# A change to a kernel

A Trainium2 kernel in Tile. Each change is traced through the code before it is run; then its result is given, and at the end why.

## The inputs

From the reference program:

~~~python
D_MODEL = 1024
BATCH = 1
SEQ = 256
DEPTH = 1
HEAD_DIM = 64
N_HEADS_FOX = 8
N_HEADS_MOBA = 8
FOX_WIDTH = N_HEADS_FOX * HEAD_DIM
MOBA_WIDTH = N_HEADS_MOBA * HEAD_DIM
MIX_WIDTH = FOX_WIDTH + MOBA_WIDTH
IN_WIDTH = 3 * FOX_WIDTH + 3 * MOBA_WIDTH + N_HEADS_FOX
Q_BLOCK = 128
MOBA_BLOCK = 256
MOBA_TOPK = 3
MOBA_Q_CHUNK = 64
NUM_BUCKETS = 32
MAX_DISTANCE = 128
N_EXPERTS = 32
TOP_K = 4
D_EXPERT = D_MODEL
SWIGLU_LIMIT = 7.0
SWIGLU_ALPHA = 1.702
EXPERT_ROW_BLOCK = 128
RMS_EPS = 1e-6
D_FF = 2816
F_GROUPS = 4
F_GROUP_CH = 128
F_WIDTH = F_GROUPS * F_GROUP_CH
DA_HEADS = 4
DA_HEAD_DIM = 64
DA_V_DIM = 2 * DA_HEAD_DIM
QK_WIDTH = DA_HEADS * 2 * DA_HEAD_DIM
V_WIDTH = DA_HEADS * DA_V_DIM
GATE_WIDTH = 2 * D_MODEL
IN_WIDTH_2 = F_WIDTH + 2 * QK_WIDTH + V_WIDTH + GATE_WIDTH
REL_BUCKETS = 32
REL_MAX_DIST = 128
NORM_EPS = 1e-6
SUBLN_EPS = 1e-5
_drawn_inputs = setup_inputs
def setup_inputs(seed=0):
    out = dict(first_inputs(seed))
    for name, value in second_inputs(seed + 1).items():
        if name != "x":
            out[name + "_2"] = value
    return out
def setup_inputs(seed=0):
    import zlib
    import numpy as np
    out = dict(_drawn_inputs(seed))
    spreads = {}
    factors = {'g_post_ffn': 3.39,
     'b_router': 2.841,
     'b_gate_up': 8.0,
     'b_down': 8.0,
     'ffn1_norm_2': 6.884,
     'mix_norm_2': 4.402,
     'lambda_q2_2': 37.52,
     'lambda_k2_2': 200.0,
     'subln_g_2': 179.325,
     'ffn2_norm_2': 29.562,
     'final_norm_2': 22.516,
     'rel_bias_2': 7.101,
     'lambda_k1_2': 4.118}
    for name, (base, spread) in spreads.items():
        noise = np.random.default_rng([zlib.crc32(name.encode()), seed]).standard_normal(out[name].shape)
        drawn = base * np.exp(spread * noise) if base else spread * noise
        out[name] = jnp.asarray(drawn.astype(out[name].dtype))
    for name, factor in factors.items():
        out[name] = (out[name] * factor).astype(out[name].dtype)
    return out
~~~

## The kernel

This version passes the check below. Parts that the changes do not touch are left out, as marked.

~~~python
import numpy as np
from contextlib import ExitStack
import concourse.bass as bass
import concourse.tile as tile
from concourse import mybir
import concourse._compat as _compat
def _quiet(msg, *args, **kwargs):
    pass
_compat.warn_once_per_call_stack = _quiet
_compat.log.warn_once_per_call_stack = _quiet
try:
    bass.log.warn_once_per_call_stack = _quiet
# ... lines 13 to 16 left out
BF = mybir.dt.bfloat16
# ... lines 18 to 22 left out
PSUM = bass.MemoryType.PSUM
AX = mybir.AxisListType
T, D, KD = 256, 1024, 8
NE, SL = 32, 64
# ... lines 27 to 39 left out
def _consts():
    p = np.arange(128)
    ident = np.eye(128)
# ... lines 43 to 50 left out
    c1 = np.concatenate([ident, ones, iota, sel3, sel4], axis=1).astype(np.float32)
# ... lines 52 to 78 left out
def build(tc, A, out, dbg=None):
# ... lines 80 to 83 left out
    keep = ctx.enter_context(tc.tile_pool(name="keep", bufs=1))
# ... lines 85 to 101 left out
    ident, ones, iota, sel3 = c1[:, 0:128], c1[:, 128:256], c1[:, 256:384], c1[:, 384:416]
    sel4 = c1[:, 416:424]
    def V(name, j=None):
        a, b = _V[name]
        return vecs[:, a:b] if j is None else vecs[:, a + j:a + j + 1]
# ... lines 107 to 109 left out
    for n, js in (("ada", (0,)), ("win", (0,)), ("ada", (1,)), ("win", (1,)), ("ada", (2, 3)), ("small", ()),
                  ("win", (2, 5)), ("bexp", ()), ("ada", (4,)), ("win", (3,)), ("ada", (5, 6)), ("win", (4,)),
                  ("ada", (7,)), ("wout", (0,)), ("ada", (8, 9)), ("wout", (1,)), ("ada", (10, 11))):
        for j in js:
# ... lines 114 to 118 left out
    for e in range(NE):
        for j in range(4):
            add(("gu", e, j), A["w_gate_up"][e, 256 * j:256 * j + 256, :].rearrange("(k p) f -> p k f", p=128))
        for j in range(2):
            add(("dn", e, j), A["w_down"][e, 512 * j:512 * j + 512, :].rearrange("(k p) f -> p k f", p=128))
    def plan_ffn(n):
        for c in range(11):
            add((n, "gu", c), A[n + "_gu"][c])
            if c % 2 == 0:
                k0 = 2 * c
                nk = min(4, NFF - k0)
                add((n, "dn", c // 2), A[n + "_wd"][128 * k0:128 * (k0 + nk), :].rearrange("(k p) f -> p k f", p=128),
# ... lines 131 to 142 left out
    tiles = {}
    state = {"issued": 0, "done": {}}
    first2 = index["ffn1", "gu", 0]
    last_e = index["gu", NE - 1, 0]
    second_e = index["dn", 1, 0]
    def fill():
        while state["issued"] < len(plan):
            i = state["issued"]
            key, src, cols, parts = plan[i]
            if src is None:
# ... lines 153 to 155 left out
            free = [(state["done"].get(c, 0) if c is not None else -1, r, n)
                    for r, rg in enumerate(rings[:1 if i >= first2 else 2 if i >= last_e else 4 if i >= second_e else 5])
                    for n, c in enumerate(rg["slots"]) if c is None or c in state["done"]]
            if not free:
                return
            _, r, n = min(free)
# ... lines 162 to 176 left out
    def chunk(key):
        return tiles[index[key]]
    def release(key):
        i = index[key]
        tiles.pop(i)
        state["done"][i] = len(state["done"])
        fill()
    def split(pool, src, shape, tag, bufs, pattern=None):
        hi = pool.tile(shape, F32R, name=tag + "h", bufs=bufs)
        lo = pool.tile(shape, F32R, name=tag + "l", bufs=bufs)
        nc.scalar.activation(hi, src, AF.Copy)
        nc.vector.tensor_tensor(lo, src, hi.bitcast(F32), op=OP.subtract)
        return hi, lo
    class Stream:
# ... lines 191 to 193 left out
        def _make(self, n, eng=None):
            while self.made < min(n, len(self.pieces)):
# ... lines 196 to 198 left out
                src = view(chunk(key) if key else None)
# ... lines 200 to 206 left out
                nc.scalar.activation(dh, src, AF.Copy)
                (eng or nc.vector).tensor_tensor(dl, src, dh.bitcast(F32), op=OP.subtract)
                if last:
                    release(key)
                self.t[self.made] = (hi, lo)
                self.made += 1
        def get(self):
            self._make(self.used + 1)
            self.used += 1
            return self.t.pop(self.used - 1)
        def ahead(self, n=None, eng=None):
            self._make(self.used + (self.bufs - 1 if n is None else n), eng)
# ... lines 219 to 247 left out
    pa = fa.enter_context(tc.tile_pool(name="pa", bufs=1, side="right"))
    fs = ExitStack()
    ps = fs.enter_context(tc.tile_pool(name="psa", bufs=2, space=PSUM))
# ... lines 251 to 277 left out
    for q in range(4):
        for key, cuts in ((("ada", q), (0, 2048, 3072, 4096)), (("win", 0), (1024 * q, 1024 * q + 1024)),
                          (("win", 1), (1024 * q, 1024 * q + 1024))):
            for a, b in zip(cuts, cuts[1:]):
                nc.sync.dma_start(chunk(key)[:, a:b], A[key[0]][key[1]][:, a:b])
# ... lines 283 to 292 left out
    def csb_half(c):
        p = ps.tile([128, 512], F32, name="mm")
        for i in range(4):
            nc.tensor.matmul(p[:, 128 * i:128 * i + 128], lhsT=sg[:, 4 * c + i:4 * c + i + 1].to_broadcast([128, 128]),
                             rhs=ident, start=True, stop=True, skip_group_check=True)
# ... lines 298 to 301 left out
    def ada_cols(j, i, col):
        w = chunk(("ada", j))[:, 2048 + 1024 * i:3072 + 1024 * i]
        nc.vector.tensor_tensor_reduce(out=w, in0=w, in1=csb, scale=1.0, scalar=0.0, op0=OP.mult, op1=OP.add,
                                       accum_out=mod[:, col:col + 1])
        if i == 1:
            release(("ada", j))
    ada_row = {}
    def ada_rows(j, r, tag="sc"):
        w = chunk(("ada", j))
# ... lines 311 to 316 left out
        if r == 0:
            ada_row[0] = pa.tile([128, 256], F32, name="row", bufs=1)
            nc.scalar.activation(ada_row[0], p, AF.Copy)
        else:
            nc.vector.tensor_add(ada_row[0], ada_row[0], p)
    def ada_sum(n, dst, b, row=None, tag="sc", bufs=2):
        row = ada_row.pop(0) if row is None else row
# ... lines 324 to 339 left out
    rs = rstd_of(pa, pss, D, 1e-6, newton)
# ... lines 341 to 350 left out
    first = [ps.tile([128, 2, T], F32, name="vv", bufs=2) for _ in range(2)]
    first += [ps.tile([128, 2, T], F32, name="mm") for _ in range(2)]
    def first_products(n, k):
        wh, wl = ws.get()
# ... lines 355 to 371 left out
    def high(k):
        ht[k] = pa.tile([128, T], F32, name="sq", bufs=3)
        nc.scalar.activation(ht[k], xr[:, k], AF.Identity, bias=mod[:, k:k + 1], scale=gm[:, k:k + 1])
        nc.scalar.activation(hh[:, k], ht[k], AF.Copy)
    def low(k):
        (nc.gpsimd if k else nc.vector).tensor_tensor(hl[:, k], ht.pop(k), hh[:, k].bitcast(F32), op=OP.subtract)
    def ahead(n):
        ws.ahead(min(n, 16 - ws.used))
    P = first_products
    seq = [(normed, k) for k in range(4)] + [(scale, 0), (shift, 0), (high, 0), (low, 0), (ahead, 1), (scale, 1),
                                             (high, 1), (low, 1), (ahead, 2)]
    seq += [(normed, k) for k in range(4, 8)] + [(ahead, 4), (P, 0, 0)]
    for q in range(4):
# ... lines 385 to 391 left out
        seq += [(P, 0, k + 1), (P, 1, k), (P, 1, k + 1), (ahead, 4)]
# ... lines 393 to 399 left out
    def moba_table():
# ... lines 401 to 407 left out
        nc.sync.dma_start(tbd[:, :, :].rearrange("p h c -> h p c"), tb[:, None, :].to_broadcast([8, 16, 384]))
# ... lines 409 to 413 left out
    def moba_mask(i):
        b = biasM[:, 2 * i:2 * i + 2]
        nc.gpsimd.tensor_tensor(b, b, mask[:, None, :].to_broadcast([128, 2, T]), op=OP.add)
# ... lines 417 to 422 left out
    def proj_tile(st, p, bh, bl, kk=KD, ahead=True):
        for h in range(kk // 4):
            wh, wl = st.get()
# ... lines 426 to 429 left out
            if ahead:
                st.ahead()
    def proj_tok(st, p, bh, bl, between=None):
        for k in range(KD):
            if between:
                between(k)
            wh, wl = st.get()
# ... lines 437 to 439 left out
            st.ahead()
        return p
    bg = keep.tile([128, 3072], BF, name="bg")
    def expert_bias(i):
        b = chunk(("bexp",)) if i < 8 else None
        s, r = zip(*((slice(384 * j, 384 * j + 384), rest[:, 384 * (j % 4):384 * (j % 4) + 384])
                     for j in (i, i - 1, i - 3)))
        if i < 8:
            nc.scalar.activation(bg[0:96, s[0]], b[0:96, s[0]], AF.Copy)
            nc.gpsimd.tensor_tensor(r[0][0:64], b[0:64, s[0]], bg[0:64, s[0]], op=OP.subtract)
        if 1 <= i < 9:
            nc.scalar.activation(bg[0:64, s[1]], r[1][0:64], AF.Copy)
            nc.gpsimd.tensor_tensor(r[1][0:32], r[1][0:32], bg[0:32, s[1]], op=OP.subtract)
        if i >= 3:
            nc.vector.tensor_copy(bg[0:32, s[2]], r[2][0:32])
        if i == 7:
            release(("bexp",))
    def q_tile(n, j):
        p = ps.tile([128, T], F32, name="mm")
        proj_tile(ws, p, hh, hl)
        nc.scalar.activation(qT[n][:, j], p, AF.Copy, scale=0.125)
# ... lines 461 to 465 left out
    for j in range(2):
        nc.vector.tensor_copy(kT["a"][:, 2 * j:2 * j + 2], first[2 + j])
        nc.scalar.activation(qT["a"][:, 2 * j:2 * j + 2], first[j], AF.Copy, scale=0.125)
    for j in range(4):
        nc.gpsimd.tensor_copy(wf[:, :, 8 * j:8 * j + 8], wf8)
    ws.ahead()
# ... lines 472 to 474 left out
    az = pa.tile([32, T], F32, name="sq", bufs=3)
# ... lines 476 to 479 left out
    nc.vector.scalar_tensor_tensor(az, z, -1.0, z, op0=OP.mult, op1=OP.max)
    nc.scalar.activation(az, az, AF.Exp, scale=-1.0)
    nc.vector.tensor_scalar(az, az, 1.0, None, op0=OP.add)
    nc.scalar.activation(az, az, AF.Ln)
    nc.vector.scalar_tensor_tensor(z, z, 0.0, az, op0=OP.min, op1=OP.subtract)
    def cum_of(hd):
        cum[hd] = pf8.tile([32, T], F32R, name="cumS", bufs=2)
        nc.scalar.activation(cum[hd], cum["A"], AF.Copy, scale=sel32[0:32, hd:hd + 1])
    def forget_a():
        p = ps.tile([128, 2, 32], F32, name="sc", bufs=2)
        for tt in range(2):
            nc.tensor.transpose(p[:, tt], z[:, 128 * tt:128 * tt + 128], ident[0:32, 0:32])
        nc.vector.tensor_copy(lfT, p)
    def forget_b():
# ... lines 494 to 500 left out
        nc.scalar.activation(hi, pc, AF.Copy)
# ... lines 502 to 507 left out
    def between(k):
        if k == 3:
            forget_a()
        if k == 5:
            forget_b()
        if k:
            expert_bias(k - 1)
    for tt, p in enumerate(proj_tok(ws, [ps.tile([128, 512], F32, name="mm") for _ in range(2)], hh, hl, between)):
        nc.vector.tensor_copy(vt["a"][:, tt], p)
    PT = {}
# ... lines 518 to 551 left out
    def trans(h):
        s, _ = PT[h]
        pt = ps.tile([128, 384], F32, name="pt", bufs=1)
        for i in range(3):
            nc.tensor.transpose(pt[:, 128 * i:128 * i + 128], s[:, 128 * i:128 * i + 128], ident)
        st_[h] = pa.tile([128, 384], F32, name="st", bufs=2)
        if h % 2 or h > 7:
            nc.scalar.activation(st_[h], pt, AF.Copy)
        else:
            nc.vector.tensor_copy(st_[h], pt)
    def pv(h):
        n, hd = head(h)
        _, sm = PT.pop(h)
# ... lines 565 to 578 left out
    def mixT(j, tag="sc", bufs=2):
        _, mx = pmix.pop(j)
        pt = ps.tile([128, T], F32, name=tag, bufs=bufs)
        for i in range(2):
            nc.tensor.transpose(pt[:, 128 * i:128 * i + 128], mx[:, i], ident)
        nc.scalar.activation(mh[:, j], pt, AF.Copy)
        nc.vector.tensor_tensor(ml[:, j], pt, mh[:, j].bitcast(F32), op=OP.subtract)
    proj_out("b")
    for h in range(8):
# ... lines 588 to 598 left out
        j = {1: 4, 3: 5, 4: 6, 6: 7}.get(h)
# ... lines 600 to 602 left out
        if h == 0:
            pvb = [ps.tile([128, 512], F32, name="vv", bufs=2) for _ in range(2)]
        if h < 2:
            for k in range(4 * h, 4 * h + 4):
                if k == 4 * h + 2:
                    soft(h)
                wh, wl = ws.get()
# ... lines 610 to 612 left out
                ws.ahead()
# ... lines 614 to 637 left out
    def out_products(n):
        for _ in range(n):
            k, c, tt = units.pop(0)
            if tt == 0:
                piece[c] = ws.get()
# ... lines 643 to 645 left out
            if tt == 1:
                ws.ahead()
# ... lines 648 to 660 left out
    def along(dst, col, tag="sc", bufs=2, cs=(0, 1)):
        for c in cs:
            p = ps.tile([128, 512], F32, name=tag, bufs=bufs)
            for i in range(4):
                nc.tensor.matmul(p[:, 128 * i:128 * i + 128], lhsT=col[:, 4 * c + i:4 * c + i + 1].to_broadcast(
                    [128, 128]), rhs=ident, start=True, stop=True, skip_group_check=True)
            if dst[0] is None or c and dst[1] is None:
                dst[c] = p
            elif len(dst) == 2:
                nc.scalar.activation(dst[c], p, AF.Copy)
            else:
                for i in range(2):
                    nc.scalar.activation(dst[2 * c + i], p[:, 256 * i:256 * i + 256], AF.Copy)
# ... lines 674 to 683 left out
    for h in range(8, 17):
# ... lines 685 to 694 left out
        out_products({8: 2, 9: 2, 11: 2, 13: 2, 16: 2}.get(h, 4))
        j = {9: 3, 11: 4, 13: 5, 15: 6}.get(h)
# ... lines 697 to 707 left out
        if h == 13:
            gtmb = pa.tile([128, D], F32, name="csb")
        if h in (13, 14):
            along([gtmb[:, 0:512], gtmb[:, 512:1024]], gtm, cs=(h - 13,))
        if h == 14:
            lgc = pa.tile([128, NE], F32, name="lgc")
            p = ps.tile([128, NE], F32, name="sc", bufs=2)
            for k in range(KD):
                nc.tensor.matmul(p, lhsT=mod[:, 24 + k:25 + k].to_broadcast([128, 128]), rhs=wr[:, k], start=(k == 0),
                                 stop=(k == KD - 1))
            nc.vector.tensor_add(lgc, p, V("b_router"))
        if h == 15:
            xt = pa.tile([128, 2, D], F32, name="qkb")
# ... lines 721 to 741 left out
    def ada_last(r, i):
        w = chunk(("ada", 10 + r))
# ... lines 744 to 747 left out
        if i:
            release(("ada", 10 + r))
# ... lines 750 to 765 left out
    h2t = keep.tile([128, 2, D], F32, name="bias8")
# ... lines 767 to 773 left out
    def turned(tt, src):
        for c in range(2):
            p = flip[tt, c] = ps.tile([128, 4, 128], F32, name=("mm", "vv")[tt], bufs=2)
            for i in range(4):
                k = 4 * c + i
                nc.tensor.transpose(p[:, i], src[:, tt, 128 * k:128 * k + 128], ident)
    def taken(tt, eng):
        for c in range(2):
            d, p = xT[:, 4 * c:4 * c + 4, 128 * tt:128 * tt + 128], flip.pop((tt, c))
            if eng[c] == "a":
                nc.scalar.activation(d, p, AF.Copy)
# ... lines 785 to 794 left out
    gfb = [pa.tile([128, 256], F32, name="mix", bufs=4) for _ in range(4)]
# ... lines 796 to 849 left out
    rows = [pa.tile([128, 256], F32, name="sq", bufs=3) for _ in range(2)]
    for i in range(2):
        nc.scalar.activation(rows[i], pa_[:, 256 * i:256 * i + 256], AF.Copy)
# ... lines 853 to 876 left out
    for tt in range(2):
        nc.vector.tensor_scalar(S0[:, tt], iota[:, 0:SL], posm[:, tt, 0:1], None, op0=OP.is_equal)
# ... lines 879 to 901 left out
    xe = pe.tile([128, 4, 128], F32, name="xe", bufs=2)
    nc.scalar.activation(xe, p, AF.Copy)
    fs.close()
    ps = fm.enter_context(tc.tile_pool(name="pse", bufs=1, space=PSUM, reuse_waits="tile"))
    big = ExitStack()
    pacc = big.enter_context(tc.tile_pool(name="pacc", bufs=1, space=PSUM, side="right", reuse_waits="tile"))
    acc2 = [pacc.tile([128, 2, T], F32, name=f"acc{i}") for i in range(4)]
    acc = [acc2[k // 2][:, k % 2] for k in range(KD)]
    sel = pe.tile([128, NE], BF, name="sel")
    nc.vector.tensor_copy(sel, sel3)
    def slots(e, r, pair=None, S=None):
        z, nb = ("z", 1) if r else ("", 2)
        po = posm[:, :, e]
        if r:
            po = pe.tile([128, 2], F32, name="poz")
            nc.vector.tensor_scalar(po, posm[:, :, e], float(-(32 + SL * r)), None, op0=OP.add)
        made, S = S, pe.tile([128, 2, SL], F32, name="S" + z, bufs=nb) if S is None else S
        if r or e % 2 == 0:
            pair = pe.tile([128, 2, 128], F32, name="Sg" + z, bufs=nb)
        c = slice(0, 128) if r else slice(SL * (e % 2), SL * (e % 2) + SL)
        for tt in range(2):
            if made is None:
                nc.vector.tensor_scalar(S[:, tt], iota[:, 0:SL], po[:, tt:tt + 1], None, op0=OP.is_equal)
# ... lines 925 to 941 stand in the diff
            nc.tensor.transpose(p[:, 128 * tt:128 * tt + 128], Sg[:, tt], ident)
        s = (pool or pe).tile([128, T], F32, name="SgT" + ("z" if r else ""), bufs=1)
        nc.scalar.activation(s, p, AF.Copy)
        return s
    def again(src):
# ... lines 947 to 957 stand in the diff
                    for hf in range(2):
                        c = 1024 * i + 512 * hf
                        nc.tensor.matmul(p[64 * hf:64 * hf + 64], lhsT=lse, rhs=bg[0:96, c:c + 512], start=True,
                                         stop=False, skip_group_check=True)
                for kk in range(2):
                    k = 2 * j + kk
                    if r:
                        wk = again(A["w_gate_up"][e, 128 * k:128 * k + 128, 1024 * i:1024 * i + 1024])
                    else:
                        wk = w[:, kk, 1024 * i:1024 * i + 1024]
                    x = xe[:, k % 4, 64 * (k // 4):64 * (k // 4) + 64]
# ... lines 969 to 976 stand in the diff
        nc.scalar.activation(s, g, AF.Sigmoid, scale=1.702)
        nc.vector.tensor_mul(s, g, s)
        l = pe.tile([128, 512], F32, name="yz" if r else "lin", bufs=1)
        for c in (slice(0, 256), slice(256, 512)):
# ... lines 981 to 997 stand in the diff
            nc.tensor.matmul(py[64 * oh_:64 * oh_ + 64], lhsT=lse, rhs=bg[0:96, c:c + 512], start=True, stop=False,
                             skip_group_check=True)
        return py
    def down(e, py, at, r=0):
        for c in range(2):
            w = None if r else chunk(("dn", e, c)).rearrange("p (k f) -> p k f", k=4)
            for j in range(4):
                if r:
                    wk = again(A["w_down"][e, 512 * c + 128 * j:512 * c + 128 * j + 128, :])
                else:
                    wk = w[:, j]
                for oh_ in range(2):
                    nc.tensor.matmul(py[64 * oh_:64 * oh_ + 64], lhsT=at[:, j, 64 * c:64 * c + 64],
                                     rhs=wk[:, 512 * oh_:512 * oh_ + 512], start=False, stop=(c == 1 and j == 3),
                                     skip_group_check=True)
        if r:
# ... lines 1014 to 1021 stand in the diff
                nc.vector.tensor_copy(pair["y"][o:o + 64, c], py[0:64, c])
        else:
            nc.scalar.activation(pair["y"][o:o + 64, 0:512], py[0:64], AF.Copy)
        nc.vector.tensor_copy(pair["y"][o:o + 64, 512:1024], py[64:128])
    pair = {}
    def combine2(y, s, ks):
        for k in ks:
            nc.tensor.matmul(acc[k], lhsT=y[:, 128 * k:128 * k + 128], rhs=s, start=False, stop=False,
                             skip_group_check=True)
    def combine(y, s):
        for dd in range(4):
            for oh_ in range(2):
                nc.tensor.matmul(acc[4 * oh_ + dd], lhsT=y[64 * oh_:64 * oh_ + 64, 128 * dd:128 * dd + 128],
                                 rhs=s[64 * oh_:64 * oh_ + 64, :], start=False, stop=False, skip_group_check=True)
    def slots_q(e, n, shape, tag, g=None):
        po = pe.tile([128, 2], F32, name="poz", bufs=1)
        nc.vector.tensor_scalar(po, posm[:, :, e], -64.0, None, op0=OP.add)
        S = pe.tile(shape, F32, name=tag, bufs=1)
        for tt in range(2):
            nc.vector.tensor_scalar(S[:, tt, 0:32 * n].rearrange("p (g s) -> p g s", g=n),
                                    iota[:, None, 0:32].to_broadcast([128, n, 32]), po[:, tt:tt + 1],
                                    None if g is None else gate[:, tt, e:e + 1], op0=OP.is_equal,
                                    **({} if g is None else {"op1": OP.mult}))
        return S
    def gather_q(e, xe, p):
        S = slots_q(e, 1, [128, 2, SL], "Sz")
        for tt in range(2):
            for g in range(4):
                nc.tensor.matmul(p[32 * g:32 * g + 32, 0], lhsT=S[:, tt, 0:32], rhs=h2t[:, tt, T * g:T * g + T],
                                 start=(tt == 0), stop=(tt == 1), skip_group_check=True)
        x = pe.tile([128, T], F32, name="SgTz", bufs=1)
        nc.scalar.activation(x, p[:, 0], AF.Copy)
# ... lines 1054 to 1060 stand in the diff
            for g in range(4):
                c = slice(512 * g, 512 * g + 512)
                if k < 0:
# ... lines 1064 to 1071 stand in the diff
        nc.vector.tensor_scalar(g, p[0:64], 7.0, None, op0=OP.min)
        s = pe.tile([128, 512], F32, name="sig", bufs=1)[0:64]
        nc.scalar.activation(s, g, AF.Sigmoid, scale=1.702)
# ... lines 1075 to 1080 stand in the diff
            nc.tensor.transpose(p[:, j], l[:, 128 * j:128 * j + 128], ident[0:64, 0:64])
        at = pe.tile([128, 4, 64], F32, name="aTq")
        nc.scalar.activation(at, p, AF.Copy)
        st = sgT(slots_q(e, 4, [128, 2, 128], "Sgz", 1), 1)
        p = ps.tile([128, 512], F32, name="rot", bufs=1)
        lse = sel[0:96, e:e + 1].to_broadcast([96, 32])
        for o in range(2):
            nc.tensor.matmul(p[64 * o:64 * o + 32], lhsT=lse, rhs=bg[0:96, 2048 + 512 * o:2560 + 512 * o], start=True,
                             stop=False, skip_group_check=True)
        for j in range(4):
            for o in range(2):
                for c in range(2):
                    w = chunk(("dn", e, c)).rearrange("p (k f) -> p k f", k=4)
                    g = 64 * o + 32 * c
                    nc.tensor.matmul(p[g:g + 32], lhsT=at[:, j, 32 * c:32 * c + 32],
                                     rhs=w[:, j, 512 * o:512 * o + 512], start=(c == 1 and j == 0), stop=(j == 3),
                                     skip_group_check=True)
        y = pe.tile([128, 512], F32, name="yz", bufs=1)
        nc.scalar.activation(y, p, AF.Copy)
        return y, st
    bias2 = keep2.tile([128, 4, 2, T], F32, name="bias2")
    bscr = {}
    def buckets():
        pk = pl8.tile([128, T], I32, name="pk")
        pq = pl8.tile([128, 2], I32, name="pq")
        nc.gpsimd.dma_start(pk, bass.AP(tensor=A["pos"].tensor, offset=A["pos"].offset, ap=[[0, 128], [1, T]]))
        nc.gpsimd.dma_start(pq, A["pos"].rearrange("(a p) -> p a", p=128))
        bscr["b"] = bucket = pl8.tile([128, 2, T], BF, name="bucket")
        def hl(t, shape, nm):
            parts = []
            for i, (op, by) in enumerate(((OP.arith_shift_right, 12), (OP.bitwise_and, 4095))):
                ti = pl8.tile([128, 512], I32, name="aTz")[:, 0:shape[1]]
                nc.vector.tensor_scalar(ti, t, by, None, op0=op)
                if nm == "pk":
                    tf = pe.tile([128, 512], F32, name=("sig", "lin")[i], bufs=1)[:, 0:T]
                else:
                    tf = pl8.tile(shape, F32, name=nm + str(i))
# ... lines 1118 to 1122 left out
        qh, ql = hl(pq, [128, 2], "pq")
        rel = pe.tile([128, 2, T], F32, name="glu", bufs=1)
        for a in range(2):
            r1 = pl8.tile([128, 512], F32, name="aTz")[:, 0:T]
# ... lines 1127 to 1129 left out
        n = pl8.tile([128, 2, T], F32, name="nrel")
# ... lines 1131 to 1136 left out
    def bias_step(b):
        m = pl8.tile([128, 2, T], U8, name="bm", bufs=1)
        nc.vector.tensor_scalar(m, bscr["b"], float(b), None, op0=OP.is_equal)
        for h in range(4):
            t0 = _V["rel_bias_2"][0] + 4 * b + h
            val = vecs[:, t0:t0 + 1]
            if b == 0:
                nc.vector.tensor_copy(bias2[:, h], val[:, :, None].to_broadcast([128, 2, T]))
            else:
                nc.vector.copy_predicated(bias2[:, h], m, val[:, :, None].to_broadcast([128, 2, T]))
# ... lines 1147 to 1149 left out
    def ffn_pieces(n):
        gu_, dn_ = [], []
        for t in range(NFF):
            gu_.append([((n, "gu", t // 2), lambda c, t=t, i=i, h=h: c.rearrange("p (k n) -> p k n", k=KD)[
                :, 4 * h:4 * h + 4, 256 * i + 128 * (t % 2):256 * i + 128 * (t % 2) + 128],
                t % 2 == 1 and i == 1 and h == 1) for i in range(2) for h in range(2)])
            dn_.append([((n, "dn", t // 4), lambda c, t=t, h=h: c[:, 1024 * (t % 4) + 512 * h:
# ... lines 1157 to 1171 left out
        for tt in range(2):
            nc.scalar.activation(gate[:, tt], lg[:, tt], AF.Exp, bias=nm2[:, tt:tt + 1])
            nc.vector.scalar_tensor_tensor(gate[:, tt], gate[:, tt], 1.0, mk[:, tt], op0=OP.mult, op1=OP.mult,
                                           accum_out=gs[:, tt:tt + 1])
        nc.vector.reciprocal(gs, gs)
        for tt in range(2):
            nc.vector.tensor_scalar(gate[:, tt], gate[:, tt], gs[:, tt:tt + 1], None, op0=OP.mult)
        dump("gate", gate)
    gates()
    S, Sg = slots(0, 0, None, S0)
    for i in range(4):
        nc.vector.memset(acc2[i], 0.0)
    def rounds():
        full = [ET.PE, ET.Activation, ET.DVE, ET.Pool]
        why = "a count of at most 256 tokens"
        v = nc.values_load(cnt[0:1, NE:NE + 1], engines=full, min_val=0, max_val=T,
                           skip_runtime_bounds_check_because=why)
        with tc.If(v > 32 + SL):
            for e in range(NE):
                v = nc.values_load(cnt[0:1, e:e + 1], engines=full, min_val=0, max_val=T,
                                   skip_runtime_bounds_check_because=why)
                with ExitStack() as st:
# ... lines 1194 to 1202 stand in the diff
        if e == 2:
            close_ring()
            pl8 = fm.enter_context(tc.tile_pool(name="pl8", bufs=1, side="right", reuse_waits="tile"))
            buckets()
        if e == NE - 1:
            close_ring()
            close_ring()
            pws = fw.enter_context(tc.tile_pool(name="pws", bufs=1, reuse_waits="tile"))
            ws = Stream(pws, pieces, 8)
        nxt = slots(e + 1, 0, Sg) if e + 1 < NE else None
        v = nc.values_load(cnt[0:1, e:e + 1], engines=[ET.PE, ET.Activation, ET.DVE], min_val=0, max_val=T,
# ... lines 1214 to 1259 stand in the diff
        if nxt:
            Sg = nxt[1]
        for _ in range(2):
            if steps and e >= 2:
                steps.pop(0)()
        if e == 21:
            rounds()
    nc.scalar.preload_act_table_set(LNEXP)
    pss = ps.tile([128, T], F32, name="rot", bufs=1)
    sums = []
    for k in range(KD):
        nc.tensor.matmul(acc[k], lhsT=pend[0][:, 128 * k:128 * k + 128], rhs=pend[1], start=False, stop=True,
                         skip_group_check=True)
        if k % 2:
            sq = pe.tile([128, 512], F32, name=("sig", "xe", "xe", "glu")[k // 2], bufs=1 + (1 < k < 6))[
                :, :].rearrange("p (i t) -> p i t", i=2)
            nc.scalar.activation(sq, acc2[k // 2], AF.Square)
            if 1 < k < KD - 1:
                nc.vector.tensor_add(sq, sq, sums)
            if k < KD - 1:
                sums = sq
    for n, q in enumerate((sums, sq)):
# ... lines 1282 to 1284 left out
    ws.ahead(1)
    ws.ahead(2, nc.gpsimd)
    rs_y = keep.tile([128, KD, T], F32, name="bias8")[:, 0]
    v = pe.tile([128, 512], F32, name="lin", bufs=1)[:, 0:T]
    nc.vector.tensor_scalar(v, pss, 1.0 / D, 1e-6, op0=OP.mult, op1=OP.add)
    nc.scalar.activation(rs_y, v, AF.Ln)
    nc.scalar.activation(rs_y, rs_y, AF.Exp, scale=-0.5)
    ws.ahead(4, nc.gpsimd)
# ... lines 1293 to 1295 left out
    pb2 = fb.enter_context(tc.tile_pool(name="pb2", bufs=1, side="right", reuse_waits="tile"))
    pg = fb.enter_context(tc.tile_pool(name="pg", bufs=1, space=PSUM, reuse_waits="tile"))
    def begin(xh, xl, g, make_x, add, third):
        p = []
        pss = pg.tile([128, T], F32, name="ss", bufs=1)
        w = []
        sums = []
        def products(k):
            if k == 0:
                p[:] = [pg.tile([128, 2, T], F32, name="gu", bufs=3) for _ in range(2)]
            if k % 4 == 0:
                w[:] = [ws.get() for _ in range(4)]
# ... lines 1308 to 1311 left out
        def high(k):
            nc.scalar.activation(xh[:, k], xT[:, k], AF.Copy, scale=V(g, k))
        def low(*ks):
            for k in ks:
# ... lines 1316 to 1327 left out
        if add:
# ... lines 1329 to 1337 left out
            ws.ahead(6)
            square(4)
            ws.ahead(8)
            square(6)
            for k in range(KD):
                products(k)
                if k == 4:
                    ws.ahead(4)
                if k == 5:
                    sum_of(sums[0], True, True)
                    r = rstd_of(pb2, pss, D, 1e-6)
        else:
            for k in range(KD + 2):
                if k < KD:
                    make_x(k)
                    if k == 2:
                        ws.ahead(6)
# ... lines 1355 to 1367 left out
                if k in (5, 8):
                    ws.ahead(4)
            r = rstd_of(pb2, pss, D, 1e-6)
# ... lines 1371 to 1374 left out
    def ffn(n, g, make_x, add):
# ... lines 1376 to 1387 left out
        def gu(t):
            p = pg.tile([128, 2, T], F32, name="gu", bufs=3)
# ... lines 1390 to 1392 left out
        def evac(t, p):
            a = pf_.tile([128, 2, T], F32, name="a", bufs=2)
            nc.vector.tensor_tensor(a, p, r[:, None, :].to_broadcast([128, 2, T]), op=OP.mult)
# ... lines 1396 to 1399 left out
        def dn(ts):
            for h in range(2):
                w = [ws.get() for _ in ts]
                if len(ts) > 1 and h == 1:
                    ws.ahead(4)
# ... lines 1405 to 1409 left out
                if len(ts) == 1:
                    ws.ahead()
        ws.ahead()
        for t in range(2):
            evac(t, first[t])
        for t in range(2, NFF):
            gu(t)
            dn([t - 2])
        dn([NFF - 2, NFF - 1])
        fx.close()
        return pd
    def mixer(make_x):
# ... lines 1422 to 1429 left out
        dft = keep.tile([128, 1536], F32, name="bg")
# ... lines 1431 to 1433 left out
        held = [rings[1]["pool"].tile([128, 4096], F32, name=f"ring{i}") for i in range(2)]
# ... lines 1435 to 1439 left out
        def pt(evac):
            p = pg.tile([128, 2, T], F32, name="gu", bufs=3)[:, 0]
            proj_tile(ws, p, xh, xl)
            evac(p)
        def ptok(dst):
            p = [pg.tile([128, 512], F32, name="gu", bufs=3) for _ in range(2)]
            for tt, p in enumerate(proj_tok(ws, p, xh, xl)):
                nc.scalar.activation(dst[:, tt], p, AF.Copy, scale=rt[:, tt:tt + 1])
        att = {}
        def sc2(h, qt):
# ... lines 1450 to 1452 left out
            pps = [ps_.tile([128, T], F32, name="sc", bufs=2) for _ in range(2)]
# ... lines 1454 to 1470 left out
        def pa(h):
            p = ps_.tile([128, 2, T], F32, name="at", bufs=1)
            for qt in range(2):
                a = att.pop((h, qt))
                for kt in range(2):
                    nc.tensor.transpose(p[:, kt, 128 * qt:128 * qt + 128], a[:, 128 * kt:128 * kt + 128], ident)
            at_[h] = pmx.tile([128, 2, T], F32, name="atT", bufs=2)
            nc.scalar.activation(at_[h], p, AF.Copy)
        def pb(h):
            at = at_.pop(h)
            po = ps_.tile([128, T], F32, name="ot", bufs=1)
            for kt in range(2):
                nc.tensor.matmul(po, lhsT=v2[:, kt, 128 * h:128 * h + 128], rhs=at[:, kt], start=(kt == 0),
# ... lines 1484 to 1489 left out
        def pc(h):
            o, sq = o_.pop(h)
            po = pg.tile([128, T], F32, name="ss", bufs=1)
# ... lines 1493 to 1495 left out
            nc.scalar.activation(oh[:, h], o, AF.Copy)
# ... lines 1497 to 1499 left out
        def fa(g):
            c = dft
            p = ps_.tile([128, 2, T], F32, name="at", bufs=1)
# ... lines 1503 to 1508 left out
            nc.scalar.activation(at_[g], p, AF.Copy)
        def fb(g):
# ... lines 1511 to 1515 left out
            nc.scalar.activation(yh[:, g], po, AF.Copy)
# ... lines 1517 to 1541 left out
        prt = ps_.tile([128, 2, T], F32, name="at", bufs=1)
        for tt in range(2):
            nc.tensor.transpose(prt[:, tt, 0:128], r[:, 128 * tt:128 * tt + 128], ident)
# ... lines 1545 to 1566 left out
        def split_merged(nt):
            m = ms[nt]
            nc.scalar.activation(gh[:, nt], m[:, 0], AF.Copy)
            nc.gpsimd.tensor_tensor(gl[:, nt], m[:, 0], gh[:, nt].bitcast(F32), op=OP.subtract)
        for nt in range(KD):
            p = pg.tile([128, 2, T], F32, name="gu", bufs=3)
# ... lines 1573 to 1593 left out
    def out_proj(k):
        def second_half(t):
            wh, wl = ws.get()
# ... lines 1597 to 1599 left out
            ws.ahead()
        if k == 0:
            pp = [pg.tile([128, 2, T], F32, name="gu", bufs=3) for _ in range(2)]
            for t in range(4):
                po[t] = pp[t // 2][:, t % 2]
                wh, wl = ws.get()
# ... lines 1606 to 1608 left out
                ws.ahead()
# ... lines 1610 to 1615 left out
        elif 1 < k < 6:
            po[k + 2] = pg.tile([128, 2, T], F32, name="gu", bufs=3)[:, 0]
            proj_tile(ws, po[k + 2], gh, gl, KD, k < 5)
        elif k == 6:
            ws.ahead()
    pd = ffn("ffn2", "ffn2_norm_2", out_proj, True)
    nc.scalar.preload_act_table_set(LNEXP)
    xg = pb2.tile([128, KD, T], F32, name="big_h")
    xsq = pb2.tile([128, KD, T], F32, name="big_l")
    sums = []
    for k in range(KD):
        half_down(pd, k)
        if k % 2:
            sq = xsq[:, k - 1:k + 1]
            nc.scalar.activation(sq, xT[:, k - 1:k + 1], AF.Square)
            if k < KD - 1:
                nc.scalar.activation(xg[:, k], xT[:, k], AF.Copy, scale=V("final_norm_2", k))
# ... lines 1633 to 1635 left out
    pss = pg.tile([128, T], F32, name="ss", bufs=1)
# ... lines 1637 to 1640 left out
    rs = rstd_of(pb2, pss, D, 1e-6)
    for k in range(KD):
        if k in (1, 3, 5):
            nc.gpsimd.tensor_mul(xg[:, k], xg[:, k], rs)
        else:
            nc.vector.scalar_tensor_tensor(xg[:, k], xT[:, k], V("final_norm_2", k), rs, op0=OP.mult, op1=OP.mult)
    for c in (slice(0, 1), slice(1, 3), slice(3, 5), slice(5, 8)):
        nc.sync.dma_start(out[c].rearrange("k p t -> p k t"), xg[:, c])
# ... lines 1649 to 1662 left out
def _layout(inp):
    f = {k: np.asarray(v) for k, v in inp.items()}
    a = {}
    a["x"] = np.ascontiguousarray(f["x"][0].reshape(2, 128, D).transpose(1, 0, 2))
# ... lines 1667 to 1678 left out
    w = f["w_ada"][0].reshape(D, 48, 128)
# ... lines 1680 to 1689 left out
    a["wout"] = np.ascontiguousarray(f["w_out"][0].reshape(2, 4, 128, D).transpose(0, 2, 1, 3)).reshape(2, 128, 4096)
# ... lines 1691 to 1697 left out
    for n in ("ffn1", "ffn2"):
        g = f[n + "_wg_2"][0].reshape(D, 11, 1, 256)
        u = f[n + "_wu_2"][0].reshape(D, 11, 1, 256)
        a[n + "_gu"] = _colchunks(np.concatenate([g, u], axis=2).reshape(D, 2 * FF))
# ... lines 1702 to 1707 left out
def kernel(**inputs):
# ... lines 1709 to 1719 left out
    return np.ascontiguousarray(got.reshape(D, T).T).reshape(1, T, D)
~~~

## The check

Each version is built for the chip and then run in the instruction-level simulator with its race detector on. The run must end, and the outputs must be finite and agree with the reference within bounds. A version can fail by a data race, a semaphore race, a deadlock, NaN or inf, wrong values, a read of memory that it has not written, or a refusal by the build. The simulator fills memory that was never written with NaN and refuses most reads of bytes that still belong to an earlier tile. Tile gives a tile its slot at its first write; tiles of one tag take their slots in the order in which the code first writes them, while other ready work may be reordered; a deadlock over slots is found when the kernel is built.

## Change 1, to the kernel above

~~~diff
--- before.py
+++ after.py
@@ -925,17 +925,17 @@
             nc.vector.tensor_scalar(pair[:, tt, c], iota[:, c], po[:, tt:tt + 1], gate[:, tt, e:e + 1],
                                     op0=OP.is_equal, op1=OP.mult)
         return S, pair
-    def gather(S):
+    def gather(S, pool=None):
         p = ps.tile([128, 512], F32, name="rot", bufs=1)
         for tt in range(2):
             for h in range(2):
                 nc.tensor.matmul(p[64 * h:64 * h + 64], lhsT=S[:, tt], rhs=h2t[:, tt, 512 * h:512 * h + 512],
                                  start=(tt == 0), stop=(tt == 1), skip_group_check=True)
-        x = pe.tile([128, 512], F32, name="glu", bufs=1)
+        x = pool.tile([128, 512], F32, name="xg") if pool else pe.tile([128, 512], F32, name="glu", bufs=1)
         nc.scalar.activation(x, p, AF.Copy)
         return x
-    def gatherT(x, r=0):
-        return actT(x, pl8.tile([128, 4, 128], F32, name="xez") if r else pe.tile([128, 4, 128], F32, name="xe", bufs=2))
+    def gatherT(x, t, r=0):
+        return actT(x, pl8.tile([128, 4, 128], F32, name="xez") if r else t)
     def sgT(Sg, r=0, pool=None):
         p = ps.tile([128, T], F32, name="rot", bufs=1)
         for tt in range(2):
@@ -947,11 +947,9 @@
         w = pl8.tile([128, D], F32, name="wz", bufs=1)
         nc.gpsimd.dma_start(w, src)
         return w
-    def gate_up(e, xe, r=0, hook=None):
-        pg = ps.tile([128, 512], F32, name="h", bufs=3)
-        pl_ = ps.tile([128, 512], F32, name="h", bufs=3)
+    def gate_up(e, xe, pg, pl_, js, r=0):
         lse = sel[0:96, e:e + 1].to_broadcast([96, SL])
-        for j in range(4):
+        for j in js:
             w = None if r else chunk(("gu", e, j)).rearrange("p (k f) -> p k f", k=2)
             for i, p in enumerate((pg, pl_)):
                 if j == 0:
@@ -969,8 +967,7 @@
                     for hf in range(2):
                         nc.tensor.matmul(p[64 * hf:64 * hf + 64], lhsT=x, rhs=wk[:, 512 * hf:512 * hf + 512],
                                          start=False, stop=(k == KD - 1), skip_group_check=True)
-            if hook:
-                hook(j)
+    def act(pg, pl_, r=0):
         g = pe.tile([128, 512], F32, name="glu", bufs=1)
         nc.vector.tensor_scalar(g, pg, 7.0, None, op0=OP.min)
         s = pe.tile([128, 512], F32, name="sig", bufs=1)
@@ -981,17 +978,14 @@
             nc.vector.tensor_scalar(l[:, c], pl_[:, c], 7.0, -7.0, op0=OP.min, op1=OP.max)
             nc.vector.scalar_tensor_tensor(l[:, c], l[:, c], 1.0, s[:, c], op0=OP.add, op1=OP.mult)
         return l
-    def actT(a, t=None):
+    def actT(a, t):
         p = ps.tile([128, 4, 128], F32, name="rot", bufs=1)
         for j in range(4):
             nc.tensor.transpose(p[:, j], a[:, 128 * j:128 * j + 128], ident)
-        if t is None:
-            t = pe.tile([128, 4, 128], F32, name="aT", bufs=1)
         for j in (0, 2):
             nc.scalar.activation(t[:, j:j + 2], p[:, j:j + 2], AF.Copy)
         return t
-    def down_bias(e):
-        py = ps.tile([128, 512], F32, name="h", bufs=3)
+    def down_bias(e, py):
         lse = sel[0:96, e:e + 1].to_broadcast([96, SL])
         for oh_ in range(2):
             c = 2048 + 512 * oh_
@@ -1014,8 +1008,6 @@
             y = pe.tile([128, 512], F32, name="yz", bufs=1)
             nc.scalar.activation(y, py, AF.Copy)
             return y
-        if e % 2 == 0:
-            pair["y"] = pl8.tile([128, D], F32, name="wz", bufs=1) if e % 4 else pe.tile([128, D], F32, name="y", bufs=1)
         o = 64 * (e % 2)
         if e == NE - 1:
             for c in (slice(0, 128), slice(128, 512)):
@@ -1054,7 +1046,7 @@
         for c in range(2):
             nc.tensor.transpose(p[:, 1, 128 * c:128 * c + 128], x[:, 128 * c:128 * c + 128], ident)
         nc.scalar.activation(xe, p[:, 1], AF.Copy)
-    def gate_up_q(e, xe, p, ks):
+    def gate_up_q(e, x, p, ks):
         lse = sel[0:96, e:e + 1].to_broadcast([96, 32])
         for k in ks:
             w = chunk(("gu", e, max(k, 0) // 2)).rearrange("p (k f) -> p k f", k=2)
@@ -1064,8 +1056,7 @@
                     nc.tensor.matmul(p[32 * g:32 * g + 32], lhsT=lse, rhs=bg[0:96, c], start=True, stop=False,
                                      skip_group_check=True)
                 else:
-                    x = 128 * (k % 2) + 32 * (k // 2)
-                    nc.tensor.matmul(p[32 * g:32 * g + 32], lhsT=xe[:, x:x + 32], rhs=w[:, k % 2, c], start=False,
+                    nc.tensor.matmul(p[32 * g:32 * g + 32], lhsT=x(k), rhs=w[:, k % 2, c], start=False,
                                      stop=(k == KD - 1), skip_group_check=True)
     def act_q(p, l):
         g = pe.tile([128, 512], F32, name="glu", bufs=1)[0:64]
@@ -1075,6 +1066,31 @@
         nc.vector.tensor_scalar(l, p[64:128], 7.0, -7.0, op0=OP.min, op1=OP.max)
         nc.vector.scalar_tensor_tensor(l, l, 1.0, g, op0=OP.add, op1=OP.mult)
         nc.vector.tensor_mul(l, l, s)
+    def down_s(e, at, py):
+        lse = sel[0:96, e:e + 1].to_broadcast([96, 32])
+        for g in range(4):
+            nc.tensor.matmul(py[32 * g:32 * g + 32, 0:T], lhsT=lse, rhs=bg[0:96, 2048 + T * g:2048 + T * g + T],
+                             start=True, stop=False, skip_group_check=True)
+        l = yield
+        p = ps.tile([128, 4, 64], F32, name="rot", bufs=1)
+        for j in range(4):
+            nc.tensor.transpose(p[:, j], l[:, 128 * j:128 * j + 128], ident[0:64, 0:64])
+        nc.scalar.activation(at[:, :, 0:64], p, AF.Copy)
+        for c in range(2):
+            w = chunk(("dn", e, c)).rearrange("p (k f) -> p k f", k=4)
+            for j in range(4):
+                for g in range(4):
+                    nc.tensor.matmul(py[32 * g:32 * g + 32, 0:T], lhsT=at[:, j, 32 * c:32 * c + 32],
+                                     rhs=w[:, j, T * g:T * g + T], start=False, stop=(c == 1 and j == 3),
+                                     skip_group_check=True)
+        o = 64 * (e % 2)
+        for g in range(4):
+            d, q = pair["y"][o:o + 32, T * g:T * g + T], py[32 * g:32 * g + 32, 0:T]
+            if g % 2:
+                nc.vector.tensor_copy(d, q)
+            else:
+                nc.scalar.activation(d, q, AF.Copy)
+        yield
     def down_q(e, l):
         p = ps.tile([128, 4, 64], F32, name="rot", bufs=1)
         for j in range(4):
@@ -1194,9 +1210,13 @@
                     for r in range(1, 4):
                         st.enter_context(tc.If(v > 32 + SL * r))
                         S, Sz = slots(e, r)
-                        az = actT(gate_up(e, gatherT(gather(S), r), r),
+                        x = gatherT(gather(S), None, r)
+                        pg, pl_, py = (ps.tile([128, 512], F32, name="h", bufs=3) for _ in range(3))
+                        gate_up(e, x, pg, pl_, range(4), r)
+                        az = actT(act(pg, pl_, r),
                                   pl8.tile([128, 512], F32, name="aTz")[:, :].rearrange("p (a b) -> p a b", a=4))
-                        combine(down(e, down_bias(e), az, r), sgT(Sz, r))
+                        down_bias(e, py)
+                        combine(down(e, py, az, r), sgT(Sz, r))
     pend = None
     fw = ExitStack()
     for e in range(NE):
@@ -1214,46 +1234,60 @@
                            skip_runtime_bounds_check_because="a count of at most 256 tokens")
         xq = pe.tile([128, T], F32, name="xq")
         lq = pe.tile([64, 512], F32, name="lq")
-        ahead = {}
-        def further(ks):
-            if ks[0] < 0:
-                gather_q(e, xq, ps.tile([128, 2, T], F32, name="rot", bufs=1))
-            gate_up_q(e, xq, ahead["pq"], ks)
-        def hook(j):
-            if j == 0 and e % 2:
-                ahead["SgT"] = sgT(Sg, 0, pl8 if e % 4 == 3 else None)
-            if j == 1 and nxt and e > 2:
-                ahead["x"] = gather(nxt[0])
-            if j == 2 and nxt and e > 2:
-                ahead["xe"] = gatherT(ahead["x"])
-            if j == (2 if e > 2 else 0):
-                ahead["pq"] = ps.tile([128, 512], F32, name="h", bufs=3)
-            if e > 2 and j == 2:
+        at = pe.tile([128, 4, 128], F32, name="aT", bufs=1)
+        xn = pe.tile([128, 4, 128], F32, name="xe", bufs=2) if nxt else None
+        pl_, pg, pq = (ps.tile([128, 512], F32, name="h", bufs=3) for _ in range(3))
+        if e % 2 == 0:
+            pair["y"] = pl8.tile([128, D], F32, name="wz", bufs=1) if e % 4 else pe.tile([128, D], F32, name="y", bufs=1)
+            nc.gpsimd.memset(pair["y"], 0.0)
+        else:
+            turned_ = sgT(Sg, 0, pl8 if e % 4 == 3 else None)
+        def few(k):
+            return xe[:, k % 4, 64 * (k // 4):64 * (k // 4) + 32]
+        def further(k):
+            return xq[:, 128 * (k % 2) + 32 * (k // 2):128 * (k % 2) + 32 * (k // 2) + 32]
+        for js in ((0,), (1,), (2,)) if e < 3 else ((0, 1, 2),):
+            ks = range(2 * js[0] - (js[0] == 0), 2 * js[-1] + 2)
+            with tc.If(v > 32) as many:
+                gate_up(e, xe, pg, pl_, js)
                 with tc.If(v > SL):
-                    further(range(-1, 6))
-                for c in range(3):
-                    release(("gu", e, c))
-            if e < 3 and j < 3:
-                with tc.If(v > SL):
-                    further(range(-1 if j == 0 else 2 * j, 2 * j + 2))
+                    if js[0] == 0:
+                        gather_q(e, xq, ps.tile([128, 2, T], F32, name="rot", bufs=1))
+                    gate_up_q(e, further, pq, ks)
+            with many.Else():
+                gate_up_q(e, few, pg, ks)
+            for j in js:
                 release(("gu", e, j))
-        a = gate_up(e, xe, 0, hook)
+        x = gather(nxt[0], pl8 if e > 2 else None) if nxt else None
         if e < 3:
-            ahead["x"] = gather(nxt[0])
-        xe = ahead.get("xe")
-        if pend is not None:
-            combine2(*pend, range(4) if e % 2 == 0 else range(4, 8))
-        py = down_bias(e)
-        at = actT(a)
-        if e < 3:
-            xe = gatherT(ahead["x"])
-        down(e, py, at)
+            gatherT(x, xn)
+        def between():
+            if e > 2 and nxt:
+                gatherT(x, xn)
+            if pend is not None:
+                combine2(*pend, range(4) if e % 2 == 0 else range(4, 8))
+        with tc.If(v > 32) as many:
+            gate_up(e, xe, pg, pl_, (3,))
+            a = act(pg, pl_)
+            between()
+            down_bias(e, pl_)
+            actT(a, at)
+            down(e, pl_, at)
+            with tc.If(v > SL):
+                gate_up_q(e, further, pq, range(6, 8))
+                act_q(pq, lq)
+                combine(*down_q(e, lq))
+        with many.Else():
+            gate_up_q(e, few, pg, range(6, 8))
+            l = pe.tile([128, 512], F32, name="lin", bufs=1)[0:64]
+            act_q(pg, l)
+            between()
+            d = down_s(e, at, pl_)
+            next(d)
+            d.send(l)
         if e % 2:
-            pend = pair["y"], ahead["SgT"]
-        with tc.If(v > SL):
-            further(range(6, 8))
-            act_q(ahead["pq"], lq)
-            combine(*down_q(e, lq))
+            pend = pair["y"], turned_
+        xe = xn
         release(("gu", e, 3))
         for j in range(2):
             release(("dn", e, j))
~~~

### Trace

1. The diff, hunk by hunk.
   - `gather` takes a pool; with one, its result goes to new tag "xg" ([128,512] fp32, 2 KiB). `gatherT` and `actT` take their target tile.
   - `gate_up` takes `pg, pl_, js` and loses its hook; `act` is split off. `down_bias` takes `py`.
   - `down` no longer allocates `pair["y"]`.
   - `gate_up_q` takes a function `x(k)`. `down_s` is new: a generator for at most 32 tokens.
   - `rounds` follows the new signatures.
   - The main loop allocates three "h" banks, `aT`, `xn` and `pair["y"]` up front, memsets `pair["y"]` on gpsimd, and branches on `v > 32` with an `Else`.

2. `gather`, tag by tag. For e = 0, 1, 2 `x` sits in "glu" and `gatherT(x, xn)` follows before `act` allocates the next "glu". For e > 2 `between()` runs after `act` or `act_q` has written "glu", so could a single "glu" slot deadlock? `pl8 if e > 2` puts `x` in "xg", and `pl8` opens at e = 2. At e = 31 `nxt` is None, `x` and `xn` are None, and both uses are guarded. No cycle.

3. Space for "xg". Printed `pl8` tags, in bytes: pk 1024, bucket 1024, aTz 2048, nrel 2048, bm 512, wz 4096, xez 2048, SgT 1024, xg 2048, sum 15872, plus small pq tiles. One 4096-wide fp32 chunk is 16384 bytes. The size of the ring closed at e = 2 is left out, so the total cannot be compared with it; nothing printed exceeds a limit.

4. "h" with `bufs=3`. Each trip makes exactly three tiles. `gate_up` first writes `pg`, then `pl_`; `pq` follows inside `If(v > SL)`. `down_bias(e, pl_)` reuses the bank of `pl_`: are its earlier values still wanted? `act(pg, pl_)` has read them into `l` before, and the same tile's write-after-read is tracked. `start=True` on each 64-partition half clears and overwrites. In `rounds` three tiles are made per r, as many as before. The next trip needs only releases of the previous trip.

5. The k ranges. `ks = range(2*js[0] - (js[0] == 0), 2*js[-1] + 2)`: js (0,) gives -1, 0, 1; (1,) gives 2, 3; (2,) gives 4, 5; (0,1,2) gives -1 to 5. Then `range(6, 8)` finishes in the second block. Only k = -1 has `start=True`, and it comes first. Chunks: k = 7 reads ("gu", e, 3), released at the end; the first three are released after their block. `release`, which starts DMAs, stands outside every `If`.

6. `few(k)`: `xe[:, k % 4, 64*(k//4) : +32]` are the first 32 columns of what `gate_up` reads as 64. With v ≤ 32 the filled positions are the first 32. `gate_up_q` writes quadrant g with weight columns 512g: partitions 0–63 gate, 64–127 linear. `act_q` reads `p[0:64]` and `p[64:128]`, all written, and fills `l`, the "lin" tile cut to 64 rows.

7. `down_s`. `next(d)` issues the four bias matmuls and stops at `l = yield`; `d.send(l)` runs the rest to the last `yield`, so no StopIteration escapes. Transposing l gives column 32c + slot at [:, j], which is feature 512c + 128j + p; chunk ("dn", e, c) at j holds that row. The product at `py[32g:32g+32, 0:T]` is output columns 256g on, copied to `y[o:o+32, 256g:256g+256]`. Writes into `at[:, :, 0:64]` cover the read range 0–63.

8. PSUM bits there. The Trainium skill on PSUM says a `first_mm` clears the 2 KiB bank only on the quadrants written. Each group has its own quadrant, so bias at g = 1 does not disturb g = 0, and later `start=False` products add. The evacuation alternates ScalarE and VectorE in one bank: the skill puts collisions at bank × quadrant, these reads name different quadrants, and Tile serializes the pair anyway.

9. Are rows 32–63 of a half of `y` read without being written? On the short path only 32 rows are written, yet `combine2` contracts over all 128. `nc.gpsimd.memset(pair["y"], 0.0)` at each even e fills the tile first, in SBUF, which gpsimd may write. The matching `Sg` columns are zero because no position matches, so the product is 0 × 0.

10. The memset moves the first write of `y` to the start of the trip. At e = 4 the tile is the pe "y" slot, last held by the e = 0/1 pair, whose reads by `combine2` were at e = 2 and 3. At e = 6 it is "wz", held by the 2/3 pair, read at e = 4 and 5. At e = 21 `rounds` takes "wz" through `again`; the 18/19 pair was consumed at e = 20 and 21. Free each time.

11. `turned_ = sgT(Sg, ...)` moves to the front of odd trips. e = 5 uses pe, last consumed at e = 3; `pend` then holds the e = 3 copy in `pl8`. `Sg` has both halves by then, since `slots(e + 1, 0, Sg)` filled the second half in the trip before.

12. `xn` and `xe` with `bufs=2`: trip e reads one slot and writes the other, whose earlier tile was last read in trip e - 1. Both branches write `xn` through `between`, and exactly one runs, so `combine2` adds once.

13. Engines inside the branches: `v` is loaded for PE, Activation and DVE. `gate_up`, `act`, `between`, `down_s`, `down` and `down_q` as printed use tensor, scalar and vector only. `Else` directly follows its `If`. "lin" and "rot" get tiles in both branches, each finished within its branch. Could a wait made only in one branch be missing in the other? The generated semaphores are Tile's, and no printed line overrides them.

14. Name reuse: `pg` is a tile in the loop and a pool later, assigned before any later use; `between` replaces a function whose caller has already run.

15. Weighing: slots, indices, zero rows and branch coverage close. The riskiest new access is the 128-row `combine2` read of a half-filled `y`, closed by `nc.gpsimd.memset(pair["y"], 0.0)`. Residual doubt lies in the `pl8` room for "xg" and in slots shared across `If`/`Else`. The forecast is a pass.

Verdict before the run: it passes the check (chance of passing: 77 in 100).

### Result

The version passed the check. It also gave the right result on a Trainium2 chip.

## Why change 1 passed

A near version deadlocked:

~~~text
DeadlockException: Deadlock detected!
Tile h_2239 (needed by I-2390, InstMatmult from kernel.py::992) is waiting for a slot of tag 'h' (without tag= or offset=, a tile's tag is its name) of pool 'pse' (bufs=3); all of that tag's slots are held by h_2236, h_2237, h_2238.
If the tiles on a line above must be live at the same time, raise bufs= for their tag or give some of them another tag.
  line 1750, in kernel: with tile.TileContext(nc) as tc:
~~~

From that version to this one:

~~~diff
--- before.py
+++ after.py
@@ -1237,5 +1237,5 @@
         at = pe.tile([128, 4, 128], F32, name="aT", bufs=1)
         xn = pe.tile([128, 4, 128], F32, name="xe", bufs=2) if nxt else None
-        pg, pl_, pq, py = (ps.tile([128, 512], F32, name="h", bufs=3) for _ in range(4))
+        pl_, pg, pq = (ps.tile([128, 512], F32, name="h", bufs=3) for _ in range(3))
         if e % 2 == 0:
             pair["y"] = pl8.tile([128, D], F32, name="wz", bufs=1) if e % 4 else pe.tile([128, D], F32, name="y", bufs=1)
@@ -1271,7 +1271,7 @@
             a = act(pg, pl_)
             between()
-            down_bias(e, py)
+            down_bias(e, pl_)
             actT(a, at)
-            down(e, py, at)
+            down(e, pl_, at)
             with tc.If(v > SL):
                 gate_up_q(e, further, pq, range(6, 8))
@@ -1283,5 +1283,5 @@
             act_q(pg, l)
             between()
-            d = down_s(e, at, py)
+            d = down_s(e, at, pl_)
             next(d)
             d.send(l)
~~~

The easiest place to break is tag "h": `bufs=3` in `pse`, and one trip keeps its tiles live across an `If`/`Else`. The passing version makes exactly three, `pl_, pg, pq = (... for _ in range(3))`. It puts the down product into a bank already held: `down_bias(e, pl_)`, `down(e, pl_, at)`, `down_s(e, at, pl_)`. That is safe because `act(pg, pl_)` has read `pl_` before `down_bias` overwrites it with `start=True`. In the `Else`, `gate_up_q` and `act_q` use only `pg`.

The near version made a fourth tile, `py`. The message names h_2239, needed by the matmul at kernel.py::992, which by the hunk count is the one in `down_bias`, while h_2236, h_2237 and h_2238 hold all slots. These fit `pg`, `pl_` and `pq` in creation order. `py` is first written inside the `If`, but `pg` is still used in the `Else` (`gate_up_q(e, few, pg, range(6, 8))`), and `pq` by `gate_up_q(e, further, pq, range(6, 8))` after `down`. `pl_` has no printed use after `act`. The message lists it as held all the same, as h_2237; that it stays held until the block ends is likely, not stated.

The deciding rule is in the message: a tile waits while all `bufs` slots of its tag are held.

The trace in hindsight. The forecast was right. Step 4 decided it: "Each trip makes exactly three tiles", with `pl_` reused after `act` has read it; recounted, three tiles against `bufs=3`.

Step 12 is false in "Both branches write `xn` through `between`": for e = 0, 1, 2 the write is `gatherT(x, xn)` before the branch, and only for e > 2 with `nxt` is it in `between`.

Step 3's 15872 bytes adds up, but its total rested on left-out ring lines. The pass settles that the build found room for "xg" and no cycle over slots shared by `If` and `Else`, both left as doubts in step 15. The trace did not ask how long `pg` and `pq` stay held across the branches.

To carry over. When tiles of one tag are used in both an `If` and its `Else`, count every tile of that tag that was first written before the block and is used in it, the `Else` included and even one already read for the last time, against `bufs` at each first write inside the `If`. Reusing a held tile is sound only once its last reader comes earlier in each branch.
